# A change to a kernel

A Trainium2 kernel in raw Bass. Each change is traced through the code before it is run; then its result is given, and at the end why.

## The inputs

From the reference program:

~~~python
D_MODEL = 1024
BATCH = 1
SEQ = 256
DEPTH = 1
HEAD_DIM = 64
Q_BLOCK = 128
RMS_EPS = 1e-6
NEG_INF = -1e30
FORCE_SCORE = 1e9
N_BUCKETS = 32
BUCKET_EXACT = 16
BUCKET_MAX_DIST = 2048
A_HEADS = 4
A_CMP_LEN = 32
A_CMP_STRIDE = 16
A_PHI_HIDDEN = 128
A_SEL_BLOCK = 64
A_SEL_TOPK = 16
A_WINDOW = 512
B_GROUPS = ((128, 1), (512, 4), (2048, 16))
B_HEADS_PER_GROUP = 2
B_HEADS = B_HEADS_PER_GROUP * len(B_GROUPS)
C_HEADS = 4
D_HEADS = 4
D_Q_LORA = 256
D_KV_LORA = 128
D_NOPE = 64
D_ROPE = 32
D_VDIM = 64
ROPE_THETA = 10000.0
D_FF = 2816
FFN_CONV_WIDTH = 3
N_BRANCHES = 4
IN_SPLITS = (
    A_HEADS * HEAD_DIM,
    6 * HEAD_DIM,
    3 * A_HEADS,
    3 * B_HEADS * HEAD_DIM,
    3 * C_HEADS * HEAD_DIM,
    C_HEADS,
    D_Q_LORA,
    D_KV_LORA,
    D_ROPE,
)
D_IN = sum(IN_SPLITS)
A_OUT = A_HEADS * HEAD_DIM
B_OUT = B_HEADS_PER_GROUP * HEAD_DIM
C_OUT = C_HEADS * HEAD_DIM
D_OUT = D_HEADS * D_VDIM
DEPTH_2 = 2
CHUNK = 64
N_MEM = 256
EPS = 1e-6
IDX_HEADS = 8
def setup_inputs(seed=0):
    out = dict(first_inputs(seed))
    for name, value in second_inputs(seed + 1).items():
        if name != "x":
            out[name + "_2"] = value
    return out
def setup_inputs(seed=0):
    import zlib
    import numpy as np
    out = dict(_drawn_inputs(seed))
    spreads = {}
    factors = {'mla_q_norm': 3.219,
     'l0_ffn1_norm_2': 7.658,
     'l0_mix_norm_2': 3.895,
     'l0_a_q_norm_2': 8.0,
     'l0_a_k_norm_2': 8.0,
     'l0_idx_k_norm_2': 6.261,
     'l0_b_q_norm_2': 8.0,
     'l0_b_k_norm_2': 8.0,
     'l0_b_lq1_2': 8.0,
     'l0_b_lk1_2': 8.0,
     'l0_b_lq2_2': 21.416,
     'l0_b_subln_2': 8.0,
     'l0_mem_norm_2': 8.0,
     'l0_mem_src_norm_2': 8.0,
     'l0_mem_q_norm_2': 8.0,
     'l0_mem_k_norm_2': 8.0,
     'l0_ffn2_norm_2': 8.0,
     'l1_ffn1_norm_2': 8.0,
     'l1_mix_norm_2': 8.0,
     'l1_c_q_norm_2': 8.0,
     'l1_c_k_norm_2': 8.0,
     'l1_c_rel_bias_2': 4.272,
     'l1_mem_norm_2': 8.0,
     'l1_mem_src_norm_2': 8.0,
     'l1_mem_q_norm_2': 8.0,
     'l1_mem_k_norm_2': 8.0,
     'l1_ffn2_norm_2': 32.293,
     'l0_b_lk2_2': 8.0}
    for name, (base, spread) in spreads.items():
        noise = np.random.default_rng([zlib.crc32(name.encode()), seed]).standard_normal(out[name].shape)
        drawn = base * np.exp(spread * noise) if base else spread * noise
        out[name] = jnp.asarray(drawn.astype(out[name].dtype))
    for name, factor in factors.items():
        out[name] = (out[name] * factor).astype(out[name].dtype)
    return out
~~~

## The kernel

This version passes the check below. Parts that the changes do not touch are left out, as marked.

~~~python
import math
import numpy as np
import concourse.bass as bass
from concourse import mybir
F32 = mybir.dt.float32
F32R = mybir.dt.float32r
ACT = mybir.ActivationFunctionType
ALU = mybir.AluOpType
AX = mybir.AxisListType
P = 128
S = 256
NB = S // P
D = 1024
KT = D // P
# ... lines 15 to 23 left out
LEAD = 2
# ... lines 25 to 39 left out
        self.at, self.n = {}, 0
# ... lines 41 to 46 left out
CONST = Columns(ident=P, upto=P, ones=P, causal=S, cmp_mask=30, cmp_valid=2, cos=2 * 16, sin=2 * 16)
# ... lines 48 to 53 left out
def constants():
    c = np.zeros((P, CONST.n), np.float32)
    p = np.arange(P)
    CONST(c, "ident")[:] = np.eye(P)
# ... lines 58 to 61 left out
    end = np.arange(15) * 16 + 31
    for b in range(NB):
        t = b * P + p
        CONST(c, "cmp_mask")[:, 15 * b:15 * b + 15] = np.where(end[None, :] <= t[:, None], 0, NEG)
        CONST(c, "cmp_valid")[:, b] = t >= end[0]
# ... lines 67 to 84 left out
class Matrix:
    def __init__(self, first, count, width):
        self.first, self.count, self.width = first, count, width
        self.per = SLOT // width
        self.slots = -(-count // self.per)
    def slot(self, i):
        return self.first + i // self.per
    def offset(self, i):
        return i % self.per * self.width
    def ends_slot(self, i):
        return i == self.count - 1 or i % self.per == self.per - 1
# ... lines 96 to 102 left out
def first_in_columns():
    h64 = lambda base, i: list(range(base + 64 * i, base + 64 * i + 64))
    a_q, kv, b, c = 0, 256, 652, 1804
    tiles = []
    for t in range(2):
        tiles += h64(a_q, 2 * t) + h64(a_q, 2 * t + 1)
    tiles += h64(kv, 2) * 2 + h64(kv, 4) * 2 + h64(kv, 0) + h64(kv, 1)
    for base in (b, b + 384):
        for t in range(3):
            tiles += h64(base, 2 * t) + h64(base, 2 * t + 1)
    for base in (c, c + 256):
        for t in range(2):
            tiles += h64(base, 2 * t) + h64(base, 2 * t + 1)
    rows = (h64(kv, 3) + h64(kv, 5) + list(range(640, 652)) + list(range(b + 768, b + 1152))
            + list(range(c + 512, c + 768)) + list(range(2572, 2576)) + list(range(2576, 2992)))
    return tiles, rows
# ... lines 119 to 122 left out
def stream_plan():
# ... lines 124 to 137 left out
    out, first = {}, 0
    for name, count, width in plan:
        out[name] = Matrix(first, count, width)
        first += out[name].slots
    return out, first
def pack_stream(x):
# ... lines 144 to 149 left out
    tiles, rows = first_in_columns()
    pieces = {"in_t": by_chunk(w_in[:, tiles], P), "in_n": by_chunk(w_in[:, rows], HALF)}
# ... lines 152 to 179 left out
    for name, m in plan.items():
        assert len(pieces[name]) == m.count, name
        for i, piece in enumerate(pieces[name]):
            at = m.offset(i)
            out[m.slot(i), :, at:at + piece.shape[1]] = piece
# ... lines 185 to 211 left out
    first = [x[n][0] for n in ("norm_attn_pre", "norm_ffn_pre", "norm_attn_post", "norm_ffn_post")]
# ... lines 213 to 218 left out
NAMES = ["squares_ready", "sums_ready", "means_ready", "roots_ready", "rows_scaled", "tiles_turned",
# ... lines 220 to 222 left out
         "act_step", "dve_step", "sum_step", "rows_turned", "high_turned", "low_turned", "norm_squares",
# ... lines 224 to 228 left out
        self.engine, self.sem, self.n = engine, sem, 0
# ... lines 230 to 233 left out
class Core:
    def __init__(self, nc, stream):
# ... lines 236 to 245 left out
        self.low = self.over("low", [P, RING, SLOT], F32R, raw_at)
        self.high = t("high", [P, RING, SLOT], F32R)
        self.h = t("h", [P, NB, D])
        self.xh = t("xh", [P, KT, S], F32R)
# ... lines 250 to 275 left out
        self.gain = t("gain", [P, 2, D])
# ... lines 277 to 286 left out
        self.ident = CONST(self.const, "ident")
        self.products = self.spare[:, 0:768].rearrange("p (b g h d) -> p b g h d", b=NB, g=3, h=2)
        self.bank = [nc.alloc_psum_tensor(f"bank{i}", [P, HALF], F32) for i in range(8)]
# ... lines 290 to 306 left out
    def split_high(self, act, last):
        for n in range(self.act_next, min(last + LEAD, self.slots - 1) + 1):
            act.wait_ge(self.slot_loaded[n % RING], 16 * (n // RING + 1))
            act.activation(self.high[:, n % RING, :], self.raw[:, n % RING, :], ACT.Copy).then_inc(self.high_split, 1)
            self.act_next = n + 1
    def split_low(self, dve, last):
        for n in range(self.dve_next, min(last + LEAD, self.slots - 1) + 1):
# ... lines 314 to 318 left out
            dve.tensor_tensor(self.low[:, n % RING, :], self.raw[:, n % RING, :],
                              self.high[:, n % RING, :].bitcast(F32), ALU.subtract).then_inc(self.low_split, 1)
            self.dve_next = n + 1
    def piece(self, pe, m, i, width=None):
        if i % m.per == 0:
            pe.wait_ge(self.low_split, m.slot(i) + 1)
        at, r = m.offset(i), m.slot(i) % RING
        cut = slice(at, at + (width or m.width))
        return self.high[:, r, cut], self.low[:, r, cut]
# ... lines 328 to 332 left out
    def wait_output(self, engine, m, i, s, others):
        if m.ends_slot(i):
            engine.wait_ge(self.slot_used, m.slot(i) + 1)
        else:
            engine.wait_ge(s["banks_filled"], others)
def mm3(pe, out, left, right, start, stop):
    (lh, ll), (rh, rl) = left, right
    pe.matmul(out, lh, rh, start=start, stop=False)
    pe.matmul(out, lh, rl, start=False, stop=False)
# ... lines 342 to 350 stand in the diff
    def tensor(self, pe, s):
        pass
    def scalar(self, act, s):
        pass
    def vector(self, dve, s):
# ... lines 356 to 358 left out
class FirstLoads:
    def __init__(self, core, dram):
        self.core, self.dram = core, dram
# ... lines 362 to 364 left out
        rows = self.dram["x"].rearrange("(b p) d -> p b d", p=P)
        sp.dma_start(c.h[:, :, cut], rows[:, :, cut]).then_inc(c.x_loaded[half], 16)
    def left(self, sp):
        c, dram = self.core, self.dram
        n, gains = CONST.at["ident"][1], PARAM.at["gains"][1]
# ... lines 370 to 372 left out
    def tables(self, sp):
        c, dram = self.core, self.dram
        n, gains = CONST.at["ident"][1], PARAM.at["gains"][1]
# ... lines 376 to 380 left out
    def tensor(self, pe, s):
        c = self.core
        pe.wait_ge(c.table_loaded, 48)
        mm(pe, c.bank[4][0:10, 0:TOE], PARAM(c.param, "rel")[0:32], TABLE(self.table, "hot_rel")[0:32],
           True, True).then_inc(s["out_ready"], 1)
        mm(pe, c.bank[5][0:12, 0:TOE], PARAM(c.param, "t5")[0:32], TABLE(self.table, "hot_t5")[0:32],
           True, True).then_inc(s["out_ready"], 1)
# ... lines 388 to 397 left out
        for dst, src in self.pairs:
# ... lines 399 to 407 left out
class Turn(Stage):
    def __init__(self, core, batches, base=0):
        super().__init__(core)
        self.base, self.batches = base, []
# ... lines 412 to 429 left out
        return sum(engine in b for b in self.by[:g + 1])
    def bank(self, g):
        return self.core.bank[self.base + g % 4]
    def turn_rows(self, pe, s, n):
        for g, need, sources, width, kind, dst, gain in self.batches[n][1]:
# ... lines 435 to 441 left out
            for j, src in enumerate(sources):
                last = pe.transpose(self.bank(g)[0:width, j * P:(j + 1) * P], src, self.core.ident)
# ... lines 444 to 447 left out
        for i, src, factor, at in segments:
# ... lines 449 to 456 left out
    def copy_high(self, act, s, n):
        for g, need, sources, width, kind, dst, gain in self.batches[n][1]:
# ... lines 459 to 463 left out
            if gain is None:
                i = act.activation(out, ps, ACT.Copy)
            else:
                i = act.activation(out, ps, ACT.Copy, scale=gain)
# ... lines 468 to 471 left out
        for i, src, factor, at in segments:
# ... lines 473 to 478 left out
        for i, src, factor, at in segments:
# ... lines 480 to 486 left out
        for i, src, factor, at in segments:
# ... lines 488 to 493 left out
    def copy_low(self, dve, s, n):
        for g, need, sources, width, kind, dst, gain in self.batches[n][1]:
# ... lines 496 to 499 left out
            if kind == "pair":
                dve.wait_ge(s["turned_by_act"], self.drained("act", g))
                hi = dst[0].bitcast(F32)
                if gain is None:
# ... lines 504 to 506 left out
            elif gain is None:
# ... lines 508 to 511 left out
    def tensor(self, pe, s):
        for n in range(len(self.batches)):
            self.turn_rows(pe, s, n)
# ... lines 515 to 519 left out
        step = Steps(dve, s["dve_step"])
        for n in range(len(self.batches)):
            self.scale_rows(dve, s, n, step)
            self.copy_low(dve, s, n)
class Source:
    def __init__(self, core, rows, dst, tiles=KT, gain=None, norm=False, base=2):
# ... lines 526 to 547 stand in the diff
    def early_tensor(self, pe, s):
        for k in range(self.early):
            self.turn(pe, k).then_inc(s["next_turned"], 1)
    def early_highs(self, act, s):
        for k in range(self.early):
            act.wait_ge(s["next_turned"], k + 1)
            self.high(act, k).then_inc(s["next_high"], 1)
    def early_lows(self, dve, s):
        for k in range(self.early):
# ... lines 557 to 569 stand in the diff
        c = self.core
        pe.wait_ge(s["low_turned"], self.tiles - self.early)
        pe.wait_ge(s["wide_ready"], 1)
        for b in range(NB):
            last = pe.transpose(c.bank[7][:, b * P:(b + 1) * P], c.inv_wide[:, b, :], c.ident)
        last.then_inc(s["wide_turned"], 1)
    def scalar(self, act, s, first=0, end=KT):
        self.highs(act, s, first, end)
# ... lines 578 to 585 stand in the diff
        for b in range(NB):
            act.activation(c.xn[:, b, :], self.rows[:, b, :], ACT.Square, accum_out=c.inv[:, b:b + 1])\
               .then_inc(s["norm_squares"], 1)
        act.wait_ge(s["norm_means"], 1)
        act.activation(c.inv[:, 0:2], c.inv[:, 0:2], ACT.Sqrt).then_inc(s["norm_roots"], 1)
    def vector(self, dve, s, factor=1.0, row=False, first=0, end=KT):
        self.lows(dve, s, first, end)
# ... lines 593 to 600 stand in the diff
        dve.wait_ge(s["norm_squares"], NB)
        dve.tensor_scalar(c.inv[:, 0:2], c.inv[:, 0:2], 1.0 / D, EPS, ALU.mult, ALU.add).then_inc(s["norm_means"], 1)
        dve.wait_ge(s["norm_roots"], 1)
        dve.reciprocal(c.inv[:, 2:4], c.inv[:, 0:2]).then_inc(s["inverse_ready"], 1)
# ... lines 605 to 614 left out
class ProjectTurned(Stage):
    def __init__(self, core, name, tiles, source, dram, loads, first):
        super().__init__(core)
        self.dram, self.first = dram, first
        self.m, self.tiles, self.source, self.loads = core.plan[name], tiles, source, loads
        self.last = [(t + 1) * KT - 1 for t in range(tiles)]
        self.others = [sum(not self.m.ends_slot(i) for i in self.last[:t + 1]) for t in range(tiles)]
# ... lines 622 to 624 left out
        for rows, n, heads in (("rel_rows", 0, 10), ("t5_rows", 1, 12)):
# ... lines 626 to 629 left out
    def tensor(self, pe, s):
        c = self.core
        for half in range(2):
            self.first.wait_rows(pe, half)
            self.source.tensor(pe, s, half * KT // 2, (half + 1) * KT // 2)
        for t in range(self.tiles):
            if t == 2:
                self.source.row(pe, s)
                self.first.tensor(pe, s)
            if t >= 4:
                pe.wait_ge(s["drained_by_dve"], t - 3)
            for k in range(KT):
                if t == 0:
                    self.source.arrive(pe, s, k)
                i = t * KT + k
                last = mm3(pe, c.bank[t % 4][:, 0:S], c.piece(pe, self.m, i), (c.xh[:, k, :], c.xl[:, k, :]),
                           k == 0, k == KT - 1)
            c.finish_output(last, self.m, i, s)
    def scalar(self, act, s):
        self.source.highs(act, s, 0, KT // 2)
        self.core.split_high(act, -LEAD)
        self.source.highs(act, s, KT // 2)
        self.core.split_high(act, 1 - LEAD)
        self.source.scalar_norms(act, s)
        self.core.split_high(act, self.m.slot(self.last[-1]))
    def vector(self, dve, s):
        c = self.core
        self.source.lows(dve, s, 0, KT // 2)
        c.split_low(dve, -LEAD)
        self.source.lows(dve, s, KT // 2)
        c.split_low(dve, 1 - LEAD)
        self.source.vector_norms(dve, s, row=True)
        for t in range(self.tiles):
            c.split_low(dve, self.m.slot(self.last[t]))
# ... lines 664 to 669 left out
class Project(Stage):
    def __init__(self, core, x, jobs, loads=None, source=None, scale=False, batches=None,
# ... lines 672 to 674 left out
        self.source, self.scale = source, scale
        self.x, self.jobs, self.loads = x, jobs, loads
        self.turn = Turn(core, batches or [None] * len(jobs), base=4)
# ... lines 678 to 688 left out
    def tensor(self, pe, s):
        c = self.core
        xh, xl = self.x
        if self.source:
            self.source.tensor(pe, s)
        for n, (m, i0, kts, width, dst) in enumerate(self.jobs):
            if n >= 2:
                self.rows_there(pe, s, n - 2)
            for j, k in enumerate(kts):
                if self.source and n == 0:
                    self.source.arrive(pe, s, k)
                w = c.piece(pe, m, i0 + j, width)
                for b in range(NB):
                    cut = slice(b * P, (b + 1) * P)
                    last = mm3(pe, c.bank[2 * (n % 2) + b][:, 0:width], (xh[:, k, cut], xl[:, k, cut]), w,
                               j == 0, j == len(kts) - 1)
                if j == len(kts) - 1:
                    c.finish_output(last, m, i0 + j, s)
                else:
                    c.release(last, m, i0 + j)
            if n and self.turn.batches[n - 1][1]:
                self.rows_there(pe, s, n - 1)
                self.turn.turn_rows(pe, s, n - 1)
        if self.turn.batches[-1][1]:
            self.rows_there(pe, s, len(self.jobs) - 1)
            self.turn.turn_rows(pe, s, len(self.jobs) - 1)
    def scalar(self, act, s):
# ... lines 716 to 719 left out
        for n, (m, i0, kts, width, dst) in enumerate(self.jobs):
            c.split_high(act, m.slot(i0 + len(kts) - 1))
            c.wait_output(act, m, i0 + len(kts) - 1, s, self.others[n])
            act.activation(dst[0], c.bank[2 * (n % 2)][:, 0:width], ACT.Copy,
                           scale=c.inv[:, 2:3] if self.scale else 1.0).then_inc(s["drained_by_act"], 1)
            if self.turn.batches[n][0]:
                self.rows_there(act, s, n)
                self.turn.square_rows(act, s, n)
            if n:
                self.turn.copy_high(act, s, n - 1)
        self.turn.copy_high(act, s, len(self.jobs) - 1)
    def vector(self, dve, s):
        c = self.core
        step = Steps(dve, s["dve_step"])
        if self.source:
            self.source.lows(dve, s)
            c.split_low(dve, self.jobs[0][0].slot(self.jobs[0][1]) + 1 - LEAD)
            self.source.vector_norms(dve, s)
        for n, (m, i0, kts, width, dst) in enumerate(self.jobs):
            c.split_low(dve, m.slot(i0 + len(kts) - 1))
            c.wait_output(dve, m, i0 + len(kts) - 1, s, self.others[n])
            ps = c.bank[2 * (n % 2) + 1][:, 0:width]
            if self.scale:
# ... lines 743 to 746 left out
            if self.turn.batches[n][0]:
                self.rows_there(dve, s, n)
                self.turn.scale_rows(dve, s, n, step)
            if n:
                self.turn.copy_low(dve, s, n - 1)
        self.turn.copy_low(dve, s, len(self.jobs) - 1)
class Residual(Stage):
    TAIL = 4
    def __init__(self, core, name, x, kts, factor=1.0, gain=None, loads=None, source=None, store=None):
        super().__init__(core)
        self.source, self.store, self.following = source, store, None
        self.m, self.x, self.kts, self.factor, self.gain, self.loads = core.plan[name], x, kts, factor, gain, loads
        if gain is None:
# ... lines 760 to 764 left out
    def wait_quarter(self, engine, s, n):
        if n < 3:
            engine.wait_ge(s["quarter_done"], n + 1)
        else:
            engine.wait_ge(self.core.slot_used, self.m.slot(self.m.count - 1) + 1)
    def gpsimd(self, pool, s):
# ... lines 771 to 774 left out
        if self.store is not None:
# ... lines 776 to 780 left out
    def tensor(self, pe, s):
        c, m = self.core, self.m
        xh, xl = self.x
        if self.source:
            self.source.tensor(pe, s)
        begin = self.kts - self.TAIL
        for k in range(begin):
            self.input_wait(pe, s, k)
            for half in range(2):
                i = 2 * k + half
                w = c.piece(pe, m, i)
                for b in range(NB):
                    last = mm3(pe, self.quarter(b, half)[1], (xh[:, k, block_cut(b)], xl[:, k, block_cut(b)]), w,
                               k == 0, False)
                c.release(last, m, i)
        for n, (b, half) in enumerate(self.order):
            for k in range(begin, self.kts):
                if n == 0:
                    self.input_wait(pe, s, k)
                i = 2 * k + half
                last = mm3(pe, self.quarter(b, half)[1], (xh[:, k, block_cut(b)], xl[:, k, block_cut(b)]),
                           c.piece(pe, m, i), k == 0, k == self.kts - 1)
                if n == 3:
                    c.release(last, m, i)
            if n < 3:
                last.then_inc(s["quarter_done"], 1)
# ... lines 807 to 812 stand in the diff
        if self.source:
            self.source.arrive(pe, s, k)
    def scalar(self, act, s):
# ... lines 816 to 828 stand in the diff
               .then_inc(s["squares_ready"], 1)
            if half:
                act.wait_ge(s["means_ready"], b + 1)
                act.activation(c.stat[:, 4 + b:5 + b], c.stat[:, 4 + b:5 + b], ACT.Sqrt).then_inc(s["roots_ready"], 1)
    def vector(self, dve, s):
        c = self.core
        last = self.m.slot(self.m.count - 1)
        if self.source:
            self.source.vector(dve, s)
        c.split_low(dve, last + 1 - LEAD)
        if self.gain is not None:
# ... lines 840 to 850 left out
        step = Steps(dve, s["sum_step"])
# ... lines 852 to 868 left out
class Ffn(Residual):
    def __init__(self, core, up, down, source, factor=1.0, gain=None, conv=False, loads=None, store=None):
        super().__init__(core, down, (core.hh, core.hl), FT, factor, gain, loads, store=store)
        self.up, self.conv, self.rows = core.plan[up], conv, source
# ... lines 873 to 875 left out
        self.silu = part(2 * S, 3, S)
        self.mixed = part(2 * S, 3, HALF)
        self.scaled_in = part(2 * S + 3 * HALF, 2, HALF)
    def row_factor(self, b):
# ... lines 880 to 886 stand in the diff
            if f >= 4:
                pe.wait_ge(s["partial_ready" if self.conv else "gates_ready"], f - 3)
            for part in range(2):
# ... lines 890 to 895 stand in the diff
                    c.release(last, self.up, i)
        super().tensor(pe, s)
    def input_wait(self, pe, s, k):
        pe.wait_ge(s["hidden_ready"], k + 1)
    def scalar(self, act, s):
# ... lines 901 to 905 left out
        c.split_high(act, self.up.first)
        for step in range(FT + 1 + late):
            if step < FT:
                c.split_high(act, self.up.first + step + 1)
            if step < FT and self.conv:
# ... lines 911 to 914 left out
                for part, col in ((0, f), (1, FT + f)):
                    last = act.activation(self.mixed[:, f % 3, part * S:(part + 1) * S],
                                          self.scaled_in[:, f % 2, part * S:(part + 1) * S], ACT.Identity,
                                          bias=bias[:, col:col + 1], scale=w[:, 2, col:col + 1])
# ... lines 919 to 924 left out
            if 0 <= step - late - 1 < FT:
                f = step - late - 1
                act.wait_ge(s["gates_ready"], f + 1)
                act.activation(c.hh[:, f, :], self.product[:, f % 2, :], ACT.Copy).then_inc(s["highs_ready"], 1)
        Residual.scalar(self, act, s)
    def vector(self, dve, s):
        c = self.core
        self.rows.lows(dve, s)
        c.split_low(dve, self.up.first + 1 - LEAD)
        self.rows.vector_norms(dve, s, self.factor, row=True)
# ... lines 935 to 938 left out
        for step in range(FT + 2 + late):
# ... lines 940 to 1006 left out
class Merge(Stage):
    TILES = ((0, 1), (2,), (3, 4), (5, 6))
    BANKS = ((4, 5, 6, 7), (2, 3, 0, 1), (4, 5, 6, 7), (2, 3, 0, 1))
    def __init__(self, core, dilated):
        super().__init__(core)
        self.dilated = dilated
        self.source = Source(core, core.o, (core.oh, core.ol), 7, base=2)
# ... lines 1014 to 1020 left out
    def gate(self, pe, first, end):
        c, m = self.core, self.last_gate
        for k in range(first, end):
            w = c.piece(pe, m, k)
            for b in range(NB):
                last = mm3(pe, c.bank[b][:, :], (c.xh[:, k, block_cut(b)], c.xl[:, k, block_cut(b)]), w,
                           k == 0, k == KT - 1)
            c.release(last, m, k)
    def branch(self, pe, s, n):
        c, m, kts = self.core, self.branches[n], self.TILES[n]
        for q in range(4):
# ... lines 1032 to 1038 left out
            else:
                c.release(last, m, m.count - 1)
    def tensor(self, pe, s):
        self.gate(pe, 0, KT // 2)
        pe.wait_ge(s["heads_joined"], 1)
        self.source.tensor(pe, s, 0, 6)
        self.gate(pe, KT // 2, KT - 1)
        self.source.tensor(pe, s, 6)
        self.gate(pe, KT - 1, KT)
        pe.wait_ge(s["low_turned"], self.source.tiles)
        self.branch(pe, s, 0)
        pe.wait_ge(s["gates_ready"], 16)
        self.branch(pe, s, 1)
        pe.wait_ge(s["products_ready"], 4)
        self.branch(pe, s, 2)
        pe.wait_ge(s["products_ready"], 8)
        self.branch(pe, s, 3)
# ... lines 1056 to 1058 left out
    def scalar(self, act, s):
        c = self.core
        m = self.last_gate
        def sigmoid(n, half):
            for b in range(NB):
                if (n, half) == (3, 1):
                    act.activation(gate_value(c, n, half, b), c.bank[b][:, :], ACT.Sigmoid, scale=c.inv[:, 2 + b:3 + b])\
# ... lines 1066 to 1070 left out
        c.split_high(act, m.first)
# ... lines 1072 to 1075 left out
        c.split_high(act, m.first + 1)
        self.source.scalar(act, s, 6)
        sigmoid(0, 1)
        c.split_high(act, self.branches[0].first)
# ... lines 1080 to 1082 left out
        act.wait_ge(c.slot_used, m.slot(KT - 1) + 1)
        sigmoid(3, 1)
        c.split_high(act, self.branches[3].first)
    def vector(self, dve, s):
        c = self.core
        def product(n, q):
# ... lines 1089 to 1092 left out
            else:
                dve.wait_ge(c.slot_used, m.slot(m.count - 1) + 1)
# ... lines 1095 to 1098 left out
        self.source.vector(dve, s, first=0, end=6)
        c.split_low(dve, self.last_gate.first + 1)
        self.source.vector(dve, s, first=6)
# ... lines 1102 to 1121 left out
class Unit:
    def __init__(self, q, k, v, parts, scale, dv, finish, cols, bias=None, minus=False, extra=None):
        self.q, self.k, self.v, self.parts, self.scale, self.dv = q, k, v, parts, scale, dv
        self.finish, self.cols, self.bias, self.minus, self.extra = finish, cols, bias, minus, extra
        self.n, self.nk = len(q), sum(parts)
class Attention(Stage):
    def __init__(self, core, units, select=None, loads=None, fill=0):
# ... lines 1129 to 1138 left out
        bank = self.core.bank[self.SCORE_BANKS[i % 3]]
        return bank[:, :].rearrange("p (n k) -> p n k", n=2)[:, 0:u.n, 0:u.nk]
    def tensor(self, pe, s):
        c, units = self.core, self.units
        def score(i):
            u = units[i]
            if i >= 3:
                pe.wait_ge(s["logits_ready" if units[i - 3].bias is not None else "probs_ready"], i - 2)
            ps = self.scores(i)
            for j in range(u.n):
                last = mm(pe, ps[:, j, :], u.q[j], u.k[j], True, True)
            last.then_inc(s["scores_ready"], 1)
        def turn(i):
            u = units[i]
            pe.wait_ge(s["probs_ready"], i + 1)
            if i >= 2:
                pe.wait_ge(s["probs_copied"], i - 1)
            for j in range(u.n):
                for t, size in enumerate(u.parts):
                    at = (j * len(u.parts) + t) * P
                    last = pe.transpose(c.bank[2 + i % 2][0:size, at:at + P],
                                        c.prob[:, i % 4, j, t * P:t * P + size], c.ident)
            last.then_inc(s["probs_turned"], 1)
        def value(i):
            u = units[i]
            pe.wait_ge(s["probs_copied"], i + 1)
            if i >= 2:
                pe.wait_ge(s["out_taken"], i - 1)
            for j in range(u.n):
                for t, size in enumerate(u.parts):
                    last = mm(pe, c.bank[4 + i % 2][:, j * u.dv:(j + 1) * u.dv],
                              c.prob_t[0:size, i % 2, j * len(u.parts) + t, :], u.v[j][t],
                              t == 0, t == len(u.parts) - 1)
            last.then_inc(s["out_ready"], 1)
        for i in range(min(3, len(units))):
            score(i)
        keep_clock(pe, c, self.fill)
        for i in range(len(units) + 1):
            if i < len(units):
                turn(i)
            if i + 3 < len(units):
                score(i + 3)
            if i:
                value(i - 1)
    def scalar(self, act, s):
        c, units = self.core, self.units
        c.split_high(act, -LEAD)
        def exp(i):
# ... lines 1187 to 1190 left out
            for j in range(u.n):
                dst = c.prob[:, i % 4, j, 0:u.nk]
                src, scale = (dst, 1.0) if u.bias is not None else (self.scores(i)[:, j, :], u.scale)
                col = u.cols.start + j * (u.cols.step or 1)
                last = act.activation(dst, src, ACT.Exp, bias=c.nmax[:, col:col + 1],
                                      scale=scale, accum_out=c.den[:, col:col + 1])
            last.then_inc(s["probs_ready"], 1)
        exp(0)
        for i, u in enumerate(units):
# ... lines 1200 to 1204 left out
            size, tiles = u.parts[0], u.n * len(u.parts)
            act.activation(c.prob_t[0:size, i % 2, 0:tiles, :],
                           c.bank[2 + i % 2][0:size, 0:tiles * P].rearrange("p (n q) -> p n q", q=P),
                           ACT.Copy).then_inc(s["probs_copied"], 1)
    def vector(self, dve, s):
        c, units = self.core, self.units
        step = Steps(dve, s["dve_step"])
        def logits(i):
# ... lines 1213 to 1217 left out
            if u.bias is None:
                step(dve.tensor_reduce(c.nmax[:, u.cols], ps, AX.X, ALU.max, negate=True))
                dve.tensor_scalar(c.nmax[:, u.cols], c.nmax[:, u.cols], u.scale, None, ALU.mult)\
# ... lines 1221 to 1223 left out
            step(dve.scalar_tensor_tensor(t, ps, u.scale, u.bias, ALU.mult, ALU.subtract if u.minus else ALU.add))
            if u.extra is not None:
# ... lines 1226 to 1243 left out
class Fill:
    BANK = 5
    def __init__(self, core, groups, x):
        self.core, self.groups, self.x = core, groups, x
    def first_blocks(self, g):
        return sum(b < NB - 1 for _, _, b, _, _ in self.groups[:g + 1])
    def last_slot(self, g):
        m, i0, b, place, factor = self.groups[g]
        return m.slot(i0 + KT - 1)
    def arrive(self, pe, s, g, k):
        pass
    def tensor(self, pe, s, g):
        if g >= len(self.groups):
            return
        c = self.core
        m, i0, b, place, factor = self.groups[g]
        xh, xl = self.x
        if g:
            pe.wait_ge(s["fill_stored"], g)
        for k in range(KT):
            self.arrive(pe, s, g, k)
            w = c.piece(pe, m, i0 + k)
            last = mm3(pe, c.bank[self.BANK][:, :], (xh[:, k, block_cut(b)], xl[:, k, block_cut(b)]), w,
                       k == 0, k == KT - 1)
            if b == NB - 1:
                c.release(last, m, i0 + k)
        if b < NB - 1:
            last.then_inc(s["fill_summed"], 1)
    def split_high(self, act, g):
        if g < len(self.groups):
            self.core.split_high(act, self.last_slot(g) + self.groups[g][2] - NB + 1)
# ... lines 1275 to 1277 left out
    def store(self, act, s, g):
# ... lines 1279 to 1281 left out
        m, i0, b, place, factor = self.groups[g]
# ... lines 1283 to 1286 left out
        act.activation(place, c.bank[self.BANK][:, :], ACT.Copy, scale=factor).then_inc(s["fill_stored"], 1)
class Paired(Attention):
    SCORE_BANKS = (0, 1, 6, 7)
    OUT_BANK = 4
    def __init__(self, core, units, fill, select=None, loads=None):
# ... lines 1292 to 1295 left out
        bank = self.core.bank[self.SCORE_BANKS[i % 4]]
# ... lines 1297 to 1299 left out
        at = i % 2 * S
        return self.core.bank[self.OUT_BANK][:, at:at + u.n * u.dv]
    def tensor(self, pe, s):
        c, units = self.core, self.units
        def score(i):
            if i >= 4:
                pe.wait_ge(s["logits_ready"], i - 2)
            for j in range(2):
                for n, u in enumerate(units[i:i + 2]):
                    if j < u.n:
                        last = mm(pe, self.scores(i + n)[:, j, :], u.q[j], u.k[j], True, True)
                        if j == u.n - 1:
                            last.then_inc(s["scores_ready"], 1)
        def turn(i):
            u = units[i]
            pe.wait_ge(s["probs_ready"], i + 1)
            if i >= 2:
                pe.wait_ge(s["probs_copied"], i - 1)
            for j in range(u.n):
                for t, size in enumerate(u.parts):
                    at = (j * len(u.parts) + t) * P
                    last = pe.transpose(c.bank[2 + i % 2][0:size, at:at + P],
                                        c.prob[:, i % 4, j, t * P:t * P + size], c.ident)
            last.then_inc(s["probs_turned"], 1)
        def value(i):
            u = units[i]
            pe.wait_ge(s["probs_copied"], i + 1)
            if i >= 2:
                pe.wait_ge(s["out_taken"], i - i % 2)
            for j in range(u.n):
                for t, size in enumerate(u.parts):
                    last = mm(pe, self.out(i)[:, j * u.dv:(j + 1) * u.dv],
                              c.prob_t[0:size, i % 2, j * len(u.parts) + t, :], u.v[j][t],
                              t == 0, t == len(u.parts) - 1)
            last.then_inc(s["out_ready"], 1)
        score(0)
        score(2)
        self.groups.tensor(pe, s, 0)
        for i in range(0, len(units) + 2, 2):
            if i < len(units):
                turn(i)
                turn(i + 1)
            if i + 4 < len(units):
                score(i + 4)
            if i:
                value(i - 2)
                value(i - 1)
            self.groups.tensor(pe, s, i // 2 + 1)
    def scalar(self, act, s):
        c, units = self.core, self.units
        c.split_high(act, -LEAD)
# ... lines 1351 to 1360 left out
        def copy(i):
# ... lines 1362 to 1365 left out
            size, tiles = u.parts[0], u.n * len(u.parts)
            act.activation(c.prob_t[0:size, i % 2, 0:tiles, :],
                           c.bank[2 + i % 2][0:size, 0:tiles * P].rearrange("p (n q) -> p n q", q=P),
                           ACT.Copy).then_inc(s["probs_copied"], 1)
        self.groups.split_high(act, 0)
# ... lines 1371 to 1373 left out
        for i in range(0, len(units), 2):
# ... lines 1375 to 1379 left out
            self.groups.split_high(act, i // 2 + 1)
            self.groups.store(act, s, i // 2 + 1)
    def vector(self, dve, s):
        c, units = self.core, self.units
        step = Steps(dve, s["dve_step"])
        def logits(i):
# ... lines 1386 to 1390 left out
            step(dve.scalar_tensor_tensor(t, self.scores(i), u.scale, u.bias, ALU.mult,
                                          ALU.subtract if u.minus else ALU.add))
            if u.extra is not None:
# ... lines 1394 to 1414 left out
def scaled(core, dst, factor=None, add=False):
    def finish(dve, step, u, ps):
        r = core.rden[:, u.cols]
        step(dve.reciprocal(r, core.den[:, u.cols]))
        if factor is not None:
# ... lines 1420 to 1430 left out
class Compress(Stage):
# ... lines 1432 to 1447 left out
    def blocks(self, pe, first, end):
        c = self.core
        for l in range(first, end):
            c.piece(pe, self.m, l)
            w = c.raw[:, self.m.slot(l) % RING, self.m.offset(l):self.m.offset(l) + P]
            last = mm(pe, c.bank[0][:, 0:32], w, self.x[:, l, :], l == 0, l == 31)
            c.release(last, self.m, l)
    def tensor(self, pe, s):
        c = self.core
        self.fill.tensor(pe, s, 0)
        pe.wait_ge(s["inputs_ready"], 1)
        self.blocks(pe, 0, 16)
        pe.wait_ge(s["partial_ready"], 1)
        upto, ones = CONST(c.const, "upto"), CONST(c.const, "ones")
        mm(pe, c.bank[2][:, 0:4], upto, self.lf[:, 0, :], True, True)
        mm(pe, c.bank[2][:, 4:8], ones, self.lf[:, 0, :], True, False)
        mm(pe, c.bank[2][:, 4:8], upto, self.lf[:, 1, :], False, True).then_inc(s["scores_ready"], 1)
        for h in range(4):
            ps = c.bank[3 + h // 2][:, (h % 2) * S:(h % 2 + 1) * S]
            mm(pe, ps[:, 0:P], self.spread[:, 0, h, :], upto, True, True)
            mm(pe, ps[:, P:S], self.spread[:, 0, h, :], ones, True, False)
            last = mm(pe, ps[:, P:S], self.spread[:, 1, h, :], upto, False, True)
        last.then_inc(s["scores_ready"], 1)
        self.blocks(pe, 16, 32)
        pe.wait_ge(s["gates_ready"], 1)
        mm(pe, c.bank[7][:, 0:16], PARAM(c.param, "w2k"), self.g[:, 0, :], True, True)
        mm(pe, c.bank[6][0:16, 0:DH], self.g[:, 1, :], PARAM(c.param, "w2v"), True, True).then_inc(s["out_ready"], 1)
    def scalar(self, act, s):
        c = self.core
        step = Steps(act, s["act_step"])
        act.wait_ge(s["sums_ready"], 1)
        step(act.activation(self.t2, self.t1, ACT.Abs))
        step(act.activation(self.t2, self.t2, ACT.Exp, scale=-1.0))
# ... lines 1481 to 1485 left out
        c.split_high(act, self.m.first + self.m.slots - 1)
# ... lines 1487 to 1491 left out
        step = Steps(dve, s["dve_step"])
        step(dve.memset(c.xn[:, 1, :], 0.0))
        for rows, at in ((slice(0, DH), 0), (slice(DH, P), 16)):
# ... lines 1495 to 1529 left out
class Rope(Turn):
# ... lines 1531 to 1533 left out
    def tensor(self, pe, s):
        self.fill.tensor(pe, s, 0)
        super().tensor(pe, s)
    def scalar(self, act, s):
        self.core.split_high(act, self.core.plan["phi"].first - 1)
# ... lines 1539 to 1542 left out
        step = Steps(dve, s["dve_step"])
# ... lines 1544 to 1564 left out
class Dilated(Stage):
    def __init__(self, core, kept_products, base):
        super().__init__(core)
        c = core
        cut = slice(base, base + 12)
# ... lines 1570 to 1582 left out
        step = Steps(dve, s["dve_step"])
# ... lines 1584 to 1609 left out
class Select(Stage):
# ... lines 1611 to 1619 left out
    def tensor(self, pe, s):
        c = self.core
        for i, (b, pair) in enumerate(self.units):
            nk = (b + 1) * P
            if i >= 2:
                pe.wait_ge(s["probs_ready"], i - 1)
            for j, h in enumerate(pair):
                last = mm(pe, c.bank[i % 2][:, j * S:j * S + nk], self.q(h)[:, b * P:(b + 1) * P],
                          self.k(h)[:, 0:nk], True, True)
            last.then_inc(s["scores_ready"], 1)
    def scalar(self, act, s):
        c = self.core
        for i, (b, pair) in enumerate(self.units):
# ... lines 1633 to 1637 left out
            act.activation(self.relu[:, i % 2, :, 0:nk], ps, ACT.Relu, scale=DH ** -0.5)\
# ... lines 1639 to 1641 left out
        step = Steps(dve, s["dve_step"])
# ... lines 1643 to 1674 left out
        step = Steps(dve, s["dve_step"])
# ... lines 1676 to 1693 left out
def first_units(c, compress):
# ... lines 1695 to 1717 left out
    base = 2 * len(units)
    for b in range(NB):
        nk, parts = (b + 1) * P, [P] * (b + 1)
        keys, qs = slice(0, nk), block_cut(b)
        for heads in ((0, 2), (1, 3), (4,), (5,)):
# ... lines 1723 to 1727 left out
            units.append(Unit(q, k, v, parts, DH ** -0.5, DH, kept(c, dst),
                              slice(base + 6 * b + heads[0], base + 6 * b + heads[-1] + 1, 2),
                              rel[:, slice(4 + heads[0], 4 + heads[-1] + 1, 2), S - nk:S]))
    at = base + 12
# ... lines 1732 to 1750 left out
    return units, base
def head_batch(c, at, width, t0, gain, head=DH):
    segments, groups = [], []
    for b in range(NB):
        rows = c.u[:, b, at:at + width]
# ... lines 1756 to 1768 left out
    both = (keys[0] + queries[0], keys[1] + [(g[0] + NB, *g[1:]) for g in queries[1]])
# ... lines 1770 to 1786 left out
def out_turn(c, tiles, gain=None, segments=()):
# ... lines 1788 to 1798 left out
def first_mixer(c, dram, first):
# ... lines 1800 to 1804 left out
        for tile, rows, g in ((0, q[:, 0:P], "mla_q"), (1, q[:, P:2 * P], "mla_q"), (2, kv, "mla_kv")):
# ... lines 1806 to 1811 left out
    st = [ProjectTurned(c, "in_t", 15, Source(c, c.h, x, gain="attn_pre", norm=True), dram,
                        Loads(spread(dram["rel_rows"], dram["rel_wide"])), first),
          Project(c, x, jobs,
                  Loads((c.bias[:, 0:10, :], toeplitz(dram["rel_wide"], 10)),
                        (c.gain[:, 0, :], dram_row(dram, "attn_post")), (c.gain[:, 1, :], dram_row(dram, "ffn_post"))),
                  scale=True, batches=[None, (segments, groups), None])]
# ... lines 1818 to 1820 left out
        for n, at in enumerate((1200, 2608)):
# ... lines 1822 to 1830 left out
    units, base = first_units(c, compress)
# ... lines 1832 to 1900 left out
    rows = lambda gain: Source(c, c.h, x, gain=gain, norm=True)
# ... lines 1902 to 1915 left out
        after = [(c.bias[:, 0:16, :], toeplitz(dram["band_wide"], 16))] if layer == 0 else []
# ... lines 1917 to 1926 left out
    core = Core(nc, dram["stream"])
    first = FirstLoads(core, dram)
# ... lines 1929 to 1933 left out
        engine.nop(nofuse=True)
# ... lines 1935 to 1988 left out
~~~

## The check

Each version is built for the chip and then run in the instruction-level simulator with its race detector on. The run must end, and the outputs must be finite and agree with the reference within bounds. A version can fail by a data race, a semaphore race, a deadlock, NaN or inf, wrong values, a read of memory that it has not written, or a refusal by the build. The simulator fills memory that was never written with NaN and refuses most reads of bytes that still belong to an earlier tile.

## Change 1, to the kernel above

~~~diff
--- before.py
+++ after.py
@@ -342,9 +342,9 @@
     return pe.matmul(out, ll, rh, start=False, stop=stop)
 def mm(pe, out, left, right, start, stop):
     return pe.matmul(out, left, right, start=start, stop=stop)
-def keep_clock(pe, core, n):
+def keep_clock(pe, core, n, bank=7):
     for _ in range(n):
-        pe.matmul(core.bank[7][:, 0:S], core.xh[:, 0, 0:P], core.xh[:, 0, :], start=True, stop=True)
+        pe.matmul(core.bank[bank][:, 0:S], core.xh[:, 0, 0:P], core.xh[:, 0, :], start=True, stop=True)
 class Stage:
     def __init__(self, core):
         self.core = core
@@ -526,22 +526,27 @@
         self.core, self.rows, self.dst, self.tiles, self.norm = core, rows, dst, tiles, norm
         self.banks = {0: (0, 1, 2, 3), 4: (4, 5, 6, 7), 2: (4, 5, 6, 7, 2, 3)}[base]
         self.early = 0
+        self.step = 2 if base == 0 and tiles == KT and gain is None else 1
         n = ROWS.index(gain) * KT if gain else None
         self.gain = PARAM(core.param, "gains")[:, n:n + KT] if gain else None
     def begin_early(self):
         self.early, self.banks = 4, tuple(range(8))
     def bank(self, k):
-        return self.core.bank[self.banks[k % len(self.banks)]][:, 0:S]
+        return self.core.bank[self.banks[k // self.step % len(self.banks)]][:, 0:self.step * S]
     def turn(self, pe, k):
-        for b in range(NB):
-            last = pe.transpose(self.bank(k)[:, b * P:(b + 1) * P], self.rows[:, b, k * P:(k + 1) * P],
-                                self.core.ident)
+        for j in range(self.step):
+            for b in range(NB):
+                at = j * S + b * P
+                last = pe.transpose(self.bank(k)[:, at:at + P], self.rows[:, b, (k + j) * P:(k + j + 1) * P],
+                                    self.core.ident)
         return last
+    def place(self, n, k):
+        return self.dst[n][:, k:k + self.step, :].rearrange("p k q -> p (k q)")
     def high(self, act, k):
         scale = 1.0 if self.gain is None else self.gain[:, k:k + 1]
-        return act.activation(self.dst[0][:, k, :], self.bank(k), ACT.Copy, scale=scale)
+        return act.activation(self.place(0, k), self.bank(k), ACT.Copy, scale=scale)
     def low(self, dve, k):
-        high, low = self.dst[0][:, k, :].bitcast(F32), self.dst[1][:, k, :]
+        high, low = self.place(0, k).bitcast(F32), self.place(1, k)
         if self.gain is None:
             return dve.tensor_tensor(low, self.bank(k), high, ALU.subtract)
         return dve.scalar_tensor_tensor(low, self.bank(k), self.gain[:, k:k + 1], high, ALU.mult, ALU.subtract)
@@ -557,13 +562,18 @@
             dve.wait_ge(s["next_high"], k + 1)
             self.low(dve, k).then_inc(s["next_low"], 1)
     def tensor(self, pe, s, first=0, end=KT):
-        for k in range(max(first, self.early), min(end, self.tiles)):
-            if k >= len(self.banks):
-                pe.wait_ge(s["low_turned"], k - len(self.banks) + 1)
+        for k in range(max(first, self.early), min(end, self.tiles), self.step):
+            if k >= len(self.banks) * self.step:
+                pe.wait_ge(s["low_turned"], k // self.step - len(self.banks) + 1)
             self.turn(pe, k).then_inc(s["rows_turned"], 1)
+    AHEAD = 4
+    def begin(self, pe, s):
+        self.tensor(pe, s, 0, self.early + self.AHEAD)
+    def next(self, pe, s, k):
+        self.tensor(pe, s, k + self.early + self.AHEAD, k + self.early + self.AHEAD + 1)
     def arrive(self, pe, s, k):
         if k >= self.early:
-            pe.wait_ge(s["low_turned"], k - self.early + 1)
+            pe.wait_ge(s["low_turned"], (k - self.early) // self.step + 1)
     def row(self, pe, s):
         if not self.norm:
             return
@@ -578,8 +588,8 @@
         if self.norm:
             self.scalar_norms(act, s)
     def highs(self, act, s, first=0, end=KT):
-        for k in range(max(first, self.early), min(end, self.tiles)):
-            act.wait_ge(s["rows_turned"], k - self.early + 1)
+        for k in range(max(first, self.early), min(end, self.tiles), self.step):
+            act.wait_ge(s["rows_turned"], (k - self.early) // self.step + 1)
             self.high(act, k).then_inc(s["high_turned"], 1)
     def scalar_norms(self, act, s):
         c = self.core
@@ -593,8 +603,8 @@
         if self.norm:
             self.vector_norms(dve, s, factor, row)
     def lows(self, dve, s, first=0, end=KT):
-        for k in range(max(first, self.early), min(end, self.tiles)):
-            dve.wait_ge(s["high_turned"], k - self.early + 1)
+        for k in range(max(first, self.early), min(end, self.tiles), self.step):
+            dve.wait_ge(s["high_turned"], (k - self.early) // self.step + 1)
             self.low(dve, k).then_inc(s["low_turned"], 1)
     def vector_norms(self, dve, s, factor=1.0, row=False):
         c = self.core
@@ -807,6 +817,8 @@
             if n == 2 and self.following:
                 pe.wait_ge(s["rows_added"], 2)
                 self.following.early_tensor(pe, s)
+        if self.gain is not None:
+            keep_clock(pe, c, 24, 0)
     def row_factor(self, b):
         return self.factor
     def input_wait(self, pe, s, k):
@@ -816,13 +828,16 @@
         c = self.core
         if self.source:
             self.source.scalar(act, s)
-        c.split_high(act, self.m.slot(self.m.count - 1))
         if self.gain is None:
+            c.split_high(act, self.m.slot(self.m.count - 1))
             if self.following:
                 self.following.early_highs(act, s)
             return
+        c.split_high(act, self.m.slot(self.m.count - 1) + 1 - LEAD)
         act.activation(c.stat[:, 8:9], c.ident[:, 0:1], ACT.Sqrt)
         for n, (b, half) in enumerate(self.order):
+            if n == 2:
+                c.split_high(act, self.m.slot(self.m.count - 1))
             cut, ps = self.quarter(b, half)
             self.wait_quarter(act, s, n)
             act.activation(c.square[:, b, cut], ps, ACT.Square, accum_out=c.stat[:, 2 * b + half:2 * b + half + 1])\
@@ -880,7 +895,7 @@
         return self.core.inv[:, 4 + b:5 + b]
     def tensor(self, pe, s):
         c = self.core
-        self.rows.tensor(pe, s)
+        self.rows.begin(pe, s)
         for f in range(FT):
             if f == 1:
                 self.rows.row(pe, s)
@@ -890,6 +905,7 @@
                 for k in range(KT):
                     if f == 0 and part == 0:
                         self.rows.arrive(pe, s, k)
+                        self.rows.next(pe, s, k)
                     i = (2 * f + part) * KT + k
                     last = mm3(pe, c.bank[f % 4][:, part * S:(part + 1) * S], c.piece(pe, self.up, i),
                                (c.xh[:, k, :], c.xl[:, k, :]), k == 0, k == KT - 1)
~~~

### Trace

1. Hunks in order.
 - `keep_clock` gains a `bank` argument, default 7.
 - `Source` gains `step`: 2 only for base 0, 8 tiles, no gain. `bank`, `turn`, `high`, `low` and the new `place` then cover two tiles, 512 columns.
 - `tensor`, `highs`, `lows` and `arrive` count `rows_turned`, `high_turned` and `low_turned` in steps. New `begin`/`next` issue transposes four tiles ahead.
 - `Residual.tensor` adds 24 matmuls into bank 0 when `gain` is set.
 - `Residual.scalar` splits through last+1 first when gain is set, and the rest at `n == 2`.
 - `Ffn.tensor` uses `begin` before its loop and `next` inside f=0, part 0.

2. Paired tiles, by hand. With step 2, `tensor` takes k=0,2,4,6. `bank(k)` is `banks[k // 2 % 4]`, so banks 0,1,2,3, columns 0:512: 2048 bytes, exactly one bank. `turn(0)` writes at 0,128,256,384: tile 0 blocks 0 and 1, then tile 1 blocks 0 and 1. `place(0, 0)` flattens `dst[0][:, 0:2, :]` to 512 in (k q) order: tile 0 first, each with q = b*128 + p. The orders agree. Guard `k >= 8` is never met, so no bank is reused. Each `start` clear of the bits is harmless because transposes accumulate nothing.

3. Counts for step 2. PE gives `rows_turned` 4. `highs` waits 1,2,3,4 and gives `high_turned` 4; `lows` waits the same and gives `low_turned` 4. `arrive`: k=0,1 wait 1; k=4,5 wait 3; k=7 waits 4. Every target is reached, and each covers the pair that holds tile k.

4. Does another wait still expect 8? `row` waits `low_turned` for `self.tiles - self.early`. With step 2 and norm that would be 8 against 4. The printed users of `row` are `ProjectTurned` and `Ffn`; the printed sources `Source(c, c.h, x, gain="attn_pre", norm=True)` and the lambda `rows` take the default base 2, hence step 1. `Merge` waits for `self.source.tiles` with 7 tiles at base 2, also step 1. No printed base-0 source meets that wait; the constructions left out cannot be inspected.

5. Operands of the paired forms. ACT reads 512 fp32 of PSUM and writes SBUF. DVE `tensor_tensor` has one PSUM input and one SBUF input, which the Trainium skill permits under its PSUM rules (at most one tensor input from PSUM). The step-1 form of `place` flattens a size-1 dim, giving the old 256 columns. The gained form of `low` runs only with step 1, so one gain column per tile remains right.

6. `begin`/`next` with early 0, banks (4,5,6,7,2,3). `begin` turns k=0..3. At f=0, part 0: k=0 waits `low_turned` 1, then turns tile 4 into bank 2; k=1 turns tile 5 into bank 3; k=2 turns tile 6 into bank 4 (needs `low_turned` 1, already had 3); k=3 turns tile 7 into bank 5 (needs 2). At k=4, `next` asks for 8..9, cut by `min(end, tiles)` to nothing. All eight are turned once. f=0 accumulates in bank 0 only, so no transpose clears its bits. f=1 comes after all eight arrivals.

7. With early 4, banks are 0..7. `begin` covers 4..7 in banks 4..7 with no guard wait, exactly the old set; `next(0)` starts at 8, so nothing. This path issues in the old order.

8. Is there a cycle in step 6? ACT must finish `highs` for all eight, and DVE does `self.rows.lows(dve, s)` before `c.split_low(dve, self.up.first + 1 - LEAD)`. PE now runs the matmul of k=0 before turning tile 5, and `piece` at i=0 waits `low_split` for slot `up.first`. If that slot were split only by the printed call, DVE would need tile 7, PE would need the split, and the stage would hang.

9. Following the slot: `split_low(last)` covers through `last + LEAD`. A preceding `Residual.vector` calls `c.split_low(dve, last + 1 - LEAD)`, reaching last+1, which is the next matrix's first slot because `first += out[name].slots`. So `up.first` is split before the Ffn begins. Its high half: with gain None, ACT goes through last+2; with gain, the new first call goes through last+1. Both suffice.

10. Do k=1..3 need a second slot? `Matrix.per` is `SLOT // width`; `piece` waits only when `i % m.per == 0`. SLOT is left out, but `Merge` splits `m.first` then `m.first + 1` for eight pieces of 512 columns, consistent with four per slot, so about sixteen 128-column pieces. Tiles 0..7 of part 0 then lie in one slot. The cycle of step 8 opens provided the Ffn follows a Residual or another stage that splits ahead.

11. The delayed high split. In `Residual.scalar` with gain, n=0 and n=1 run before slot last+2 is split. The tail of this stage needs only slots through last, and `piece` for them needs low splits of at most last. DVE's printed call needs highs to last+1, given before any square. Could DVE wait for last+2 before `means_ready`, which ACT needs at a `half` quarter? Such a call would lie in lines 840 to 868, which are left out; the printed line asks for last+1 only. This stays unseen rather than refuted.

12. Bank 0 for the 24 matmuls. In Ffn, f=20 is the last user of bank 0 (f % 4) with FT=22 from D_FF=2816. PE has passed `input_wait` with `hidden_ready` 22, which follows the reads of that bank. The quarter banks are left out, yet quarters accumulate from `hidden_ready` 1 while later up outputs in banks 0..3 are still being drained, so quarters belong in 4..7. In a Residual with a base-0 source, banks 0..3 were released by `arrive`, `low_turned` 4, before the last product. ACT and DVE then read quarters in other banks.

13. What the extra matmuls read: `xh[:, 0, :]`, F32R, written by an earlier source. The next write is `high(0)` of a later stage, behind `rows_turned` from a transpose issued after the 24 on PE. The Trainium skill states that matmuls complete in program order, so that increment follows the reads. A squares buffer aliasing `xh` would collide, but its allocation is left out. A Residual whose x is xh writes `c.square` while PE still reads x for later quarters, so such an alias would be unlikely.

14. Early transposes versus bank 0: `following.early_tensor` fills banks 0..3 at n=2. The matching `early_highs` is called only under `if self.gain is None`, whereas the added call is under `gain is not None`. They do not meet in one stage.

15. Weighing. No printed line gives a fault. The riskiest change is interleaving transposes with the first products; it closes with `c.split_low(dve, last + 1 - LEAD)` of the preceding stage plus the new ACT split to last+1. Remaining exposure is a hang through the unseen DVE lines of step 11, then an unseen alias of `xh`. The forecast is that the check should pass.

Verdict before the run: it passes the check (chance of passing: 82 in 100).

### Result

The version passed the check.

## Why change 1 passed

A near version failed with a data race:

~~~text
PsumBankConflict: PSUM bank conflict (core 0): DVE READ(bank0) and the earlier Activation READ(bank0) both use PSUM bank 0, partitions 0-31, and nothing orders them: the earlier instruction is Activation instruction #195 and engine DVE is only synchronized with Activation instructions through #194.
Prior Instruction I-11667 : ACT Activation wait:S[rows_turned_odd]>=1 out=[dt.float32r@xh_53_set+256:[[2048, 128], [1, 256]]] in=[dt.float32@bank0_set+256:[[512, 128], [1, 256]], 0, 1, 0] func=ActivationFunctionType.Copy  update:S[high_turned_odd]++1
[cut]
~~~

From that version to this one:

~~~diff
--- before.py
+++ after.py
@@ -526,5 +526,6 @@
         self.core, self.rows, self.dst, self.tiles, self.norm = core, rows, dst, tiles, norm
         self.banks = {0: (0, 1, 2, 3), 4: (4, 5, 6, 7), 2: (4, 5, 6, 7, 2, 3)}[base]
-        self.early, self.paired = 0, base == 0 and tiles == KT
+        self.early = 0
+        self.step = 2 if base == 0 and tiles == KT and gain is None else 1
         n = ROWS.index(gain) * KT if gain else None
         self.gain = PARAM(core.param, "gains")[:, n:n + KT] if gain else None
@@ -532,17 +533,19 @@
         self.early, self.banks = 4, tuple(range(8))
     def bank(self, k):
-        if self.paired:
-            return self.core.bank[self.banks[k // 2]][:, k % 2 * S:(k % 2 + 1) * S]
-        return self.core.bank[self.banks[k % len(self.banks)]][:, 0:S]
+        return self.core.bank[self.banks[k // self.step % len(self.banks)]][:, 0:self.step * S]
     def turn(self, pe, k):
-        for b in range(NB):
-            last = pe.transpose(self.bank(k)[:, b * P:(b + 1) * P], self.rows[:, b, k * P:(k + 1) * P],
-                                self.core.ident)
+        for j in range(self.step):
+            for b in range(NB):
+                at = j * S + b * P
+                last = pe.transpose(self.bank(k)[:, at:at + P], self.rows[:, b, (k + j) * P:(k + j + 1) * P],
+                                    self.core.ident)
         return last
+    def place(self, n, k):
+        return self.dst[n][:, k:k + self.step, :].rearrange("p k q -> p (k q)")
     def high(self, act, k):
         scale = 1.0 if self.gain is None else self.gain[:, k:k + 1]
-        return act.activation(self.dst[0][:, k, :], self.bank(k), ACT.Copy, scale=scale)
+        return act.activation(self.place(0, k), self.bank(k), ACT.Copy, scale=scale)
     def low(self, dve, k):
-        high, low = self.dst[0][:, k, :].bitcast(F32), self.dst[1][:, k, :]
+        high, low = self.place(0, k).bitcast(F32), self.place(1, k)
         if self.gain is None:
             return dve.tensor_tensor(low, self.bank(k), high, ALU.subtract)
@@ -560,10 +563,8 @@
             self.low(dve, k).then_inc(s["next_low"], 1)
     def tensor(self, pe, s, first=0, end=KT):
-        for k in range(max(first, self.early), min(end, self.tiles)):
-            if k >= len(self.banks) and not self.paired:
-                pe.wait_ge(s["low_turned"], k - len(self.banks) + 1)
-            last = self.turn(pe, k)
-            if not self.paired or k % 2:
-                last.then_inc(s["rows_turned"], 1)
+        for k in range(max(first, self.early), min(end, self.tiles), self.step):
+            if k >= len(self.banks) * self.step:
+                pe.wait_ge(s["low_turned"], k // self.step - len(self.banks) + 1)
+            self.turn(pe, k).then_inc(s["rows_turned"], 1)
     AHEAD = 4
     def begin(self, pe, s):
@@ -573,5 +574,5 @@
     def arrive(self, pe, s, k):
         if k >= self.early:
-            pe.wait_ge(s["low_turned"], k - self.early + 1)
+            pe.wait_ge(s["low_turned"], (k - self.early) // self.step + 1)
     def row(self, pe, s):
         if not self.norm:
@@ -588,6 +589,6 @@
             self.scalar_norms(act, s)
     def highs(self, act, s, first=0, end=KT):
-        for k in range(max(first, self.early), min(end, self.tiles)):
-            act.wait_ge(s["rows_turned"], k // 2 + 1 if self.paired else k - self.early + 1)
+        for k in range(max(first, self.early), min(end, self.tiles), self.step):
+            act.wait_ge(s["rows_turned"], (k - self.early) // self.step + 1)
             self.high(act, k).then_inc(s["high_turned"], 1)
     def scalar_norms(self, act, s):
@@ -603,6 +604,6 @@
             self.vector_norms(dve, s, factor, row)
     def lows(self, dve, s, first=0, end=KT):
-        for k in range(max(first, self.early), min(end, self.tiles)):
-            dve.wait_ge(s["high_turned"], k - self.early + 1)
+        for k in range(max(first, self.early), min(end, self.tiles), self.step):
+            dve.wait_ge(s["high_turned"], (k - self.early) // self.step + 1)
             self.low(dve, k).then_inc(s["low_turned"], 1)
     def vector_norms(self, dve, s, factor=1.0, row=False):
~~~

The place most easily broken is the pairing of two 256-column tiles in one PSUM bank. The near version kept one ACT copy and one DVE subtract per tile, with `bank` returning `k % 2 * S:(k % 2 + 1) * S` of `self.banks[k // 2]`. Its `lows` waited `high_turned` for `k - self.early + 1`, so tile 0's subtract could read bank 0 once tile 0's copy had finished, while ACT's tile 1 copy still read columns 256 on of that bank. The message shows this: the ACT read has offset `bank0_set+256`, and DVE is synchronized only through #194, not #195. The DVE instruction is not printed, so that it is `low(0)` is likely.

This version makes the pair one access: `self.bank(k)` is `0:self.step * S`, 512 columns, and `place` is its destination. `lows` waits `(k - self.early) // self.step + 1`, so DVE's k=0 read waits for ACT's only read of bank 0; ACT's next copy, k=2, reads bank 1. Four pairs use four banks, so none is reused.

The rule comes from the message and agrees with the Trainium skill's PSUM page: ACT and DVE must not access one bank and quadrant at once, reads against reads included. Before the change a bank held one tile at a time, and the `low_turned` wait guarded reuse.

On a chip. No chip run of this version is shown, and a pass in the simulator leaves that open.

The trace in hindsight. The trace reached the outcome without naming the risk that the near version shows. Steps 2 and 3 hold the needed facts: pairs in banks 0 to 3, one whole-bank copy each, and `lows` waiting 1 to 4. No step asked whether ACT and DVE could read one bank together, and step 15 put the main risk in the interleaved transposes. 

Steps 9 (plan order), 10 (`SLOT`), 11 (DVE lines), 12 (quarter banks) and 13 (`xh` alias) rested on left-out lines or guesses. The pass settles, for the simulated run, that the delayed high split does not hang and that the 24 matmuls raise no reported conflict.

To carry over. When a change packs two tiles into one PSUM bank, check each ACT access of the bank against each DVE access, different columns and reads included: a wait for the first tile's copy does not order the second tile's copy.
